# A change to a kernel

A Trainium2 kernel in Tile. Each change is traced through the code before it is run; then its result is given, and at the end why.

## The inputs

From the reference program:

~~~python
D_MODEL = 2048
BATCH = 1
SEQ = 256
DEPTH = 2
DIFF_HEADS = 8
DIFF_HEAD_DIM = 64
DIFF_WIDTH = DIFF_HEADS * 2 * DIFF_HEAD_DIM
PARTIAL_ROPE_DIM = DIFF_HEAD_DIM // 4
MLA_HEADS = 8
MLA_Q_RANK = 512
MLA_KV_RANK = 256
MLA_NOPE_DIM = 128
MLA_ROPE_DIM = 64
MLA_V_DIM = 128
MLA_WIDTH = MLA_HEADS * MLA_V_DIM
IN_SIZES = (DIFF_WIDTH, DIFF_WIDTH, DIFF_WIDTH, MLA_Q_RANK, MLA_KV_RANK, MLA_ROPE_DIM, D_MODEL, D_MODEL)
IN_COLS = 3 * DIFF_WIDTH + MLA_Q_RANK + MLA_KV_RANK + MLA_ROPE_DIM + 2 * D_MODEL
D_FF = -((-8 * D_MODEL) // (3 * 256)) * 256
PLE_DIM = 256
ROPE_THETA = 500000.0
Q_BLOCK = 128
NORM_EPS = 1e-6
SUBLN_EPS = 1e-5
kernel_name = 'hybrid_diffattn_mla_gated_encoder'
_drawn_inputs = setup_inputs
def setup_inputs(seed: int = 0) -> dict:
    key = jax.random.key(seed)
    ks = iter(jax.random.split(key, 32))
    f32 = jnp.float32
    def w(shape, fan_in):
        return jax.random.normal(next(ks), shape, f32) * (fan_in ** -0.5)
    def gain(shape):
        return 1.0 + 0.02 * jax.random.normal(next(ks), shape, f32)
    x = jax.random.normal(next(ks), (BATCH, SEQ, D_MODEL), f32)
    p = jax.random.normal(next(ks), (DEPTH, BATCH, SEQ, PLE_DIM), f32)
    offsets = jax.random.randint(next(ks), (BATCH, 1), 0, SEQ, dtype=jnp.int32)
    positions = jnp.arange(SEQ, dtype=jnp.int32)[None, :] + offsets
    return {
        'x': x,
        'p': p,
        'positions': positions,
        'g_mix': gain((DEPTH, D_MODEL)),
        'w_in': w((DEPTH, D_MODEL, IN_COLS), D_MODEL),
        'lambda_q1': 0.1 * jax.random.normal(next(ks), (DEPTH, DIFF_HEAD_DIM), f32),
        'lambda_k1': 0.1 * jax.random.normal(next(ks), (DEPTH, DIFF_HEAD_DIM), f32),
        'lambda_q2': 0.1 * jax.random.normal(next(ks), (DEPTH, DIFF_HEAD_DIM), f32),
        'lambda_k2': 0.1 * jax.random.normal(next(ks), (DEPTH, DIFF_HEAD_DIM), f32),
        'g_subln': gain((DEPTH, 2 * DIFF_HEAD_DIM)),
        'g_q_latent': gain((DEPTH, MLA_Q_RANK)),
        'w_q_up': w((DEPTH, MLA_Q_RANK, MLA_HEADS * (MLA_NOPE_DIM + MLA_ROPE_DIM)), MLA_Q_RANK),
        'g_kv_latent': gain((DEPTH, MLA_KV_RANK)),
        'w_kv_up': w((DEPTH, MLA_KV_RANK, MLA_HEADS * (MLA_NOPE_DIM + MLA_V_DIM)), MLA_KV_RANK),
        'w_branch_diff': w((DEPTH, DIFF_WIDTH, D_MODEL), DIFF_WIDTH),
        'w_branch_mla': w((DEPTH, MLA_WIDTH, D_MODEL), MLA_WIDTH),
        'w_out': w((DEPTH, D_MODEL, D_MODEL), D_MODEL),
        'g_ffn': gain((DEPTH, D_MODEL)),
        'w_gate_up': w((DEPTH, D_MODEL, 2 * D_FF), D_MODEL),
        'w_down': w((DEPTH, D_FF, D_MODEL), D_FF),
        'w_ple_in': w((DEPTH, PLE_DIM, D_MODEL), PLE_DIM),
        'g_ple': gain((DEPTH, D_MODEL)),
        'w_ple_gate': w((DEPTH, D_MODEL, D_MODEL), D_MODEL),
        'g_final': gain((D_MODEL,)),
    }
def setup_inputs(seed=0):
    import zlib
    import numpy as np
    out = dict(_drawn_inputs(seed))
    spreads = {}
    factors = {'g_mix': 3.196,
     'g_subln': 5.048,
     'g_q_latent': 8.0,
     'g_kv_latent': 8.0,
     'g_ffn': 3.364,
     'g_ple': 153.422,
     'g_final': 23.891}
    for name, (base, spread) in spreads.items():
        noise = np.random.default_rng([zlib.crc32(name.encode()), seed]).standard_normal(out[name].shape)
        drawn = base * np.exp(spread * noise) if base else spread * noise
        out[name] = jnp.asarray(drawn.astype(out[name].dtype))
    for name, factor in factors.items():
        out[name] = (out[name] * factor).astype(out[name].dtype)
    return out
~~~

## The kernel

This version passes the check below. Parts that the changes do not touch are left out, as marked.

~~~python
import itertools
import math
from contextlib import ExitStack
import numpy as np
import concourse.bass as bass
import concourse.tile as tile
from concourse import mybir
from concourse._compat import with_exitstack
from concourse.masks import make_identity
F32 = mybir.dt.float32
F32R = mybir.dt.float32r
I32 = mybir.dt.int32
AF = mybir.ActivationFunctionType
ALU = mybir.AluOpType
AX = mybir.AxisListType
P = 128
T = 256
DM = 2048
NC = DM // P
DEPTH = 2
DH = 8
MH = 8
QR = 512
KVR = 256
DFF = 5632
NF = DFF // P
PLE = 256
THETA = 500000.0
EPS = 1e-6
SUB_EPS = 1e-5
MLA_SCALE = (128 + 64) ** -0.5
FF_PARTS = ((0, 14), (14, 28), (28, 44))
PT = 8
W_BUFS = 4
WARM = 8
BOTH = 14
PAD = 96 - 64 - 8
STEP = 48
FIRST = 7
NO_SYNC = mybir.DependencyInfo(mybir.DependencyClass.NoSync, mybir.DependencyReason.DATA)
TWO_PI = 2.0 * math.pi
C1 = 6.28125
C2 = float(np.float32(math.floor((TWO_PI - C1) * 2.0**20) / 2.0**20))
C3 = float(np.float32(TWO_PI - C1 - C2))
ROUND = 12582912.0
PI_IN = float(np.nextafter(np.float32(math.pi), np.float32(0)))
@with_exitstack
def encoder(ctx, tc, x, p, positions, cols, lams, wq, wk, wv, wcq, wckv, wkr, wga, wgb,
            w_q_up, w_kn, w_v, w_bd, w_bm, w_out, w_gate, w_up, w_down, w_pin, w_pg, rope_c, out):
    nc = tc.nc
    V, A, PE = nc.vector, nc.scalar, nc.tensor
    PSUM = bass.MemoryType.PSUM
    pool = lambda name, bufs=1, **k: ctx.enter_context(tc.tile_pool(name=name, bufs=bufs, **k))
    const = pool("const")
    wts = pool("wts")
    tmp = pool("tmp")
    stat = pool("stat")
    ps_mm = pool("ps_mm", 4, space=PSUM)
    ps_s = pool("ps_s", 2, space=PSUM)
    ps_at = pool("ps_at", 2, space=PSUM)
    def scratch(tag, bufs, n=T):
        return tmp.tile([P, n], F32, tag=tag, name=tag, bufs=bufs)
    def bank(ps=ps_at, tag="at", name="at", shape=(P, 2 * T)):
        return ps.tile(list(shape), F32, tag=tag, name=name)
    def tt(o, a, b, op):
        return V.tensor_tensor(out=o, in0=a, in1=b, op=op)
    def stt(o, a, s, b, op0, op1):
        return V.scalar_tensor_tensor(out=o, in0=a, scalar=s, in1=b, op0=op0, op1=op1)
    def ts(o, a, s1, s2, op0, op1=ALU.bypass):
        return V.tensor_scalar(out=o, in0=a, scalar1=s1, scalar2=s2, op0=op0, op1=op1)
    ua = [const.tile([P, 2 * T], F32R, name=f"ua{j}") for j in range(NC)]
    ub = [const.tile([P, 2 * T], F32R, name=f"ub{j}") for j in range(NC)]
    def slot(name):
        return lambda j, dt=F32: const.tile([P, 2, T], dt, tag=f"{name}{j}", name=f"{name}{j}")
    fa, fb, fc = slot("fa"), slot("fb"), slot("fc")
    def operand(t):
        return t.rearrange("p c t -> p (c t)")
    xT = const.tile([P, NC, T], F32, name="xT")
    gcol = const.tile([P, cols.shape[1] + PAD], F32, name="gcol")[:, : cols.shape[1]]
    rc = const.tile([P, rope_c.shape[1]], F32, name="rc")
    nc.scalar.dma_start(gcol, cols)
    off = {}
    at = 0
# ... lines 84 to 86 left out
    def g(name, i=0):
        return gcol[:, off[name] + i : off[name] + i + 1]
    ident = const.tile([P, P], F32, name="ident")
    make_identity(nc, ident)
    ones_r = const.tile([P, P], F32R, name="ones")
    ones = ones_r.bitcast(F32)
    V.memset(ones, 1.0)
    times = const.tile([P, 6], F32, name="times")
    for k in range(6):
# ... lines 96 to 101 left out
    def tables():
        V.tensor_copy(posf, posi)
        for i, name in enumerate("pm"):
            ang, k, r, a = (aside[j + i][:, m, :] for j in (1, 3) for m in range(2))
            ts(ang, posf, rc[:, 2 * i : 2 * i + 1], None, ALU.mult)
            ts(k, ang, 1.0 / TWO_PI, ROUND, ALU.mult, ALU.add)
            ts(k, k, ROUND, None, ALU.subtract)
            stt(r, k, -C1, ang, ALU.mult, ALU.add)
            stt(r, k, -C2, r, ALU.mult, ALU.add)
            stt(r, k, -C3, r, ALU.mult, ALU.add)
            yield
            ts(r, r, PI_IN, -PI_IN, ALU.min, ALU.max)
            stt(a, r, -1.0, r, ALU.mult, ALU.min)
            ts(a, a, math.pi / 2, None, ALU.add)
            cs = const.tile([P, T], F32, name="cos_" + name)
            sn = const.tile([P, T], F32, name="sin_" + name)
            A.activation(cs, a, AF.Sin)
            A.activation(sn, r, AF.Sin)
            ts(sn, sn, rc[:, 2 * i + 1 : 2 * i + 2], None, ALU.mult)
            got.extend([cs, sn])
            yield
    neg_lam = const.tile([P, DEPTH], F32, name="neg_lam")
    gsub = const.tile([P, DEPTH], F32, name="gsub")
    lam_s = const.tile([P, DEPTH, 2], F32, name="lam_s")
    lam_in = tmp.tile([P, 2, T], F32, tag="E", name="lam_in", bufs=2).rearrange("p l (f d) -> p l f d", f=4)
    def small_loads():
        for o, i in (
            (rc, rope_c),
            (posi, positions.to_broadcast([P, T])),
            (lam_in, lams.to_broadcast([P, DEPTH * 256]).rearrange("p (l f d) -> p l f d", l=DEPTH, f=4)),
        ):
            tc.keep_in_program_order(nc.sync.dma_start(o, i))
    def lambdas():
        prs = fb(2)
        for i in range(DEPTH):
            lam_init = 0.8 - 0.6 * math.exp(-0.3 * i)
            pr = prs[:, i, :128].rearrange("p (f d) -> p f d", f=2)
            tt(pr, lam_in[:, i, 0:2, :], lam_in[:, i, 2:4, :], ALU.mult)
            V.tensor_reduce(out=lam_s[:, i, :], in_=pr, axis=AX.X, op=ALU.add)
            A.activation(lam_s[:, i, :], lam_s[:, i, :], AF.Exp)
            tt(neg_lam[:, i : i + 1], lam_s[:, i, 1:2], lam_s[:, i, 0:1], ALU.subtract)
            ts(neg_lam[:, i : i + 1], neg_lam[:, i : i + 1], -lam_init, None, ALU.add)
            ts(gsub[:, i : i + 1], g("g_subln", i), 1.0 - lam_init, None, ALU.mult)
    def piece(src, n, high=0, low=0):
        w = wts.tile([P, PT * P], F32, tag="w32", name="w32", bufs=W_BUFS)
        lo = wts.tile([P, PT * P + 64], F32R, tag="wlo", name="wlo", bufs=3)[:, low : low + PT * P]
        if not step:
            step.append(wts.tile([P, STEP], F32, tag="step", name="step", bufs=1))
            nc.gpsimd.memset(step[0], 0.0)
        hi = wts.tile([P, PT * P + 64], F32R, tag="whi", name="whi", bufs=3)[:, high : high + PT * P]
        srcs = src if isinstance(src, list) else [src]
        m = n * P // len(srcs)
        for k, src in enumerate(srcs):
            dst = w[:, k * m : (k + 1) * m]
            if len(src.shape) == 3:
                dst = dst.rearrange("p (a b) -> p a b", a=src.shape[1])
            nc.sync.dma_start(dst, src)
        for k in range(len(srcs)):
            s = slice(k * m, (k + 1) * m)
            last_split[:] = A.activation(hi[:, s], w[:, s], AF.Copy), tt(lo[:, s], w[:, s], hi[:, s].bitcast(F32), ALU.subtract)
        if chores:
            with after_splits():
                chores.pop(0)()
        return hi, lo
    def squared(c):
        for j in range(c // 2, c // 2 + 2):
            sq0.append(fb(j))
            A.activation(sq0[j], xT[:, 2 * j : 2 * j + 2, :], AF.Square)
            if j:
                tt(sq0[0], sq0[0], sq0[j], ALU.add)
    last_split, last_mm, chores, sq0, step = [], [], [], [], []
    def after_splits():
        stack = ExitStack()
        for i in last_split:
            stack.enter_context(tc.issue_after(i.ins))
        return stack
    def emit(acc, hi, lo, at, us, first, last, inside=None):
        for j, u in enumerate(us):
            s, start, stop = slice((at + j) * P, (at + j + 1) * P), first and j == 0, last and j == len(us) - 1
            lead = PE.matmul(acc, hi[:, s], u, start=start, stop=False)
            if inside and inside[0] == j:
                with tc.issue_after(lead.ins):
                    inside[1]()
            rest = PE.matmul(acc[:, T:], lo[:, s], u[:, :T], start=False, stop=stop)
            if inside and inside[0] == j:
                tc.keep_in_program_order(rest)
    def product(src, us, inside=None):
        acc = bank(ps_mm, "mm", "mm")
        n = len(us)
        for a in range(0, n, PT):
            m = min(PT, n - a)
            hi, lo = piece(src[:, a * P : (a + m) * P], m)
            emit(acc, hi, lo, 0, us[a : a + m], a == 0, a + m == n, inside and (inside[0] - a, inside[1]))
        return acc
    def pair(src, us):
        n = len(us)
        hi, lo = piece(src.rearrange("n p m -> p n m"), 2 * n)
        for j in range(2):
            acc = bank(ps_mm, "mm", "mm")
            emit(acc, hi, lo, j * n, us, True, True)
            yield acc
    def joined(acc, o=None):
        t = scratch("join", 3)
        A.activation(t, acc[:, T:], AF.Copy)
        o = scratch("a", 4) if o is None else o
        tt(o, acc[:, :T], t, ALU.add)
        return o
    def split(u, src, gain=None):
        hi, lo = u[:, :T], u[:, T:]
        if gain is None:
            return A.activation(hi, src, AF.Copy), tt(lo, src, hi.bitcast(F32), ALU.subtract)
        return A.activation(hi, src, AF.Copy, scale=gain), stt(lo, src, gain, hi.bitcast(F32), ALU.mult, ALU.subtract)
    def rsqrt(src, n, eps, width):
        v, y, a = (stat.tile([P, 2 * DH], F32, tag="r" + s, name="r" + s, bufs=2)[:, :width] for s in "vya")
        ts(v, src, 1.0 / n, eps, ALU.mult, ALU.add)
        ts(y.bitcast(I32), v.bitcast(I32), -0.5, 1597463007.0, ALU.mult, ALU.add)
        for _ in range(3):
            stt(a, y, -0.5, y, ALU.mult, ALU.mult)
            tt(a, a, v, ALU.mult)
            stt(y, a, 1.5, y, ALU.add, ALU.mult)
        return y
    def rsqrt_column(src, y, tag):
        c = stat.tile([P, 3], F32, tag="c" + tag, name="c" + tag, bufs=1)
        h = stat.tile([P, 1], F32, tag="h" + tag, name="h" + tag, bufs=1)
        yield stt(c, times[:, :3], src, times[:, 3:], ALU.mult, ALU.add)
        yield ts(y.bitcast(I32), c[:, 0:1].bitcast(I32), -0.5, 1597463007.0 - 2.0**31, ALU.mult, ALU.add)
        for k in range(3):
            yield stt(h, y, c[:, k : k + 1], y, ALU.mult, ALU.mult)
            yield stt(y, h, -3.0, y, ALU.add, ALU.mult)
    def square_into(acc, src, first):
        if first:
            A.activation(acc, src, AF.Square)
        else:
            sq = scratch("sq", 2)
            A.activation(sq, src, AF.Square)
            tt(acc, acc, sq, ALU.add)
    def in_parts(sums):
        u = stat.tile([P, 2 * T], F32R, tag="sums", name="sums", bufs=1)
        split(u, sums)
        return u
    def row_norm(u):
        s = bank()
        for j in range(2):
            PE.matmul(s[:, :T], ones_r, u[:, j * T : (j + 1) * T], start=j == 0, stop=j == 1)
        v, a = (scratch("sh", 2) for _ in range(2))
        y = stat.tile([P, T], F32, tag="row", name="row", bufs=2)
        ts(v, s[:, :T], 1.0 / DM, EPS, ALU.mult, ALU.add)
        ts(y.bitcast(I32), v.bitcast(I32), -0.5, 1597463007.0, ALU.mult, ALU.add)
        for _ in range(3):
            stt(a, y, -0.5, y, ALU.mult, ALU.mult)
# ... lines 252 to 254 left out
    def column(row):
        t = scratch("sh", 2)
        c = stat.tile([P, 2], F32, tag="rcol", name="rcol", bufs=1)
        for b in range(2):
            tt(t[:, b * P : (b + 1) * P], row[:, b * P : (b + 1) * P], ident, ALU.mult)
        V.tensor_reduce(out=c, in_=t.rearrange("p (b t) -> p b t", b=2), axis=AX.X, op=ALU.add)
        return c
    def norm(sums, n):
        s = bank()
        for j, a in enumerate(sums):
            for b in range(2):
                PE.matmul(s[:, b : b + 1], a[:, b * P : (b + 1) * P], ones[:, 0:1], start=j + b == 0, stop=j + b == len(sums))
        return rsqrt(s[:, 0:2], n, EPS, 2)
    def spread(col, copied=True):
        s = bank()
        for b in range(2):
            PE.matmul(s[:, b * P : (b + 1) * P], col[:, b : b + 1].to_broadcast([P, P]), ident, start=b == 0, stop=b == 1)
        if not copied:
            return s[:, :T]
        row = stat.tile([P, T], F32, tag="row", name="row", bufs=2)
        A.activation(row, s[:, :T], AF.Copy)
        return row
    def normed(sums, *products):
        rows, parts = [], in_parts(sums)
        inside = (13, lambda: rows.append(row_norm(parts))), None, None
        got = [joined(product(w, us, inside=i)) for (w, us), i in zip(products, inside)]
        return rows[0], got
    def squares():
        return stat.tile([P, T], F32, tag="ssq", name="ssq", bufs=2)
    def stream(us, gain):
        acc = squares()
        def add(c):
            split(us[c], xT[:, c, :], g(gain, c))
            square_into(acc, xT[:, c, :], c == 0)
        return acc, add
    def accumulate(n, acc):
        tt(xT[:, n, :], xT[:, n, :], acc[:, :T], ALU.add)
        tt(xT[:, n, :], xT[:, n, :], acc[:, T:], ALU.add)
    krs = [const.tile([P, 2 * T], F32R, name=f"kr{j}") for j in range(2)]
# ... lines 294 to 317 left out
    def narrow(src, us):
        acc = bank(ps_mm, "mm", "mm")
        w = wts.tile([P, PT * P], F32, tag="w32", name="w32", bufs=W_BUFS)
        nc.sync.dma_start(w, src)
        w = w.rearrange("p (c m) -> p c m", m=64)
        for a in range(0, NC, PT):
            both = wts.tile([P, PT * P + 64], F32R, tag="whi", name="whi", bufs=3)[:, : PT * P]
# ... lines 325 to 331 left out
    def three(q, k):
        return [(q[:, :T], k[:, T:]), (q[:, T:], k[:, :T]), (q[:, :T], k[:, :T])]
    def scores(*maps):
        Ss = [bank(ps_s, "S", "S", (P, 2, T)) for _ in maps]
        for b in range(2):
            for j in range(len(maps[0])):
                for S, pairs in reversed(list(zip(Ss, maps))):
                    q, k = pairs[j]
                    PE.matmul(S[:, b, :], q[:, b * P : (b + 1) * P], k, start=j == 0, stop=j == len(pairs) - 1)
        return Ss
    def exps(S, E, scale):
        nm, sm, rs = (stat.tile([P, 2], F32, tag=t, name=t, bufs=4) for t in ("nm", "sm", "rsum"))
        V.tensor_reduce(out=nm, in_=S, axis=AX.X, op=ALU.max, negate=True)
        ts(nm, nm, scale, None, ALU.mult)
        for b in range(2):
            last_exp[0] = A.activation(E[:, b, :], S[:, b, :], AF.Exp, bias=nm[:, b : b + 1], scale=scale, accum_out=sm[:, b : b + 1])
        V.reciprocal(out=rs, in_=sm)
        return rs
    def turned(W, parts=False):
        tp = bank(shape=(P, 2, T))
        for kb in range(2):
            for b in range(2):
                PE.transpose(tp[:, kb, b * P : (b + 1) * P], W[:, b, kb * P : (kb + 1) * P], ident)
        wt = [tmp.tile([P, 2, T], F32R if parts else F32, tag="wt", name="wt", bufs=4) for _ in range(1 + parts)]
        A.activation(wt[0], tp, AF.Copy)
        if not parts:
            return wt[0]
        tt(wt[1], tp, wt[0].bitcast(F32), ALU.subtract)
        return wt
    def head(vals, kb, h):
        return vals[:, kb, h // 4, (h % 4) * P : (h % 4 + 1) * P]
    def weights(tag="E", dt=F32):
        return tmp.tile([P, 2, T], dt, tag=tag, name=tag, bufs=2)
# ... lines 365 to 367 left out
    def values(src, us, load=None):
        vals = stat.tile([P, 2, 2, 512], F32, tag="vals", name="vals", bufs=1)
# ... lines 370 to 373 left out
        banks = {}
# ... lines 375 to 402 left out
    for _ in range(WARM):
        PE.matmul(warm[:, :P], ones, ones, start=True, stop=True)
    def load(c, m):
        tc.keep_in_program_order(nc.sync.dma_start(xT[:, c : c + m, :], x[:, c : c + m, :]))
        for j in range(c, c + m):
            split(ua[j], xT[:, j, :], g("g_mix0", j))
    making, chunk = tables(), [0]
    for L in range(DEPTH):
        steps = values(wv[L], ua, None if L else load)
        for vd in steps:
            if L == 0:
# ... lines 414 to 424 left out
                with after_splits():
# ... lines 426 to 429 left out
                    R = row_norm(parts_)
# ... lines 431 to 436 left out
            if L:
                parts_ = in_parts(acc)
                next(steps)
                R = row_norm(parts_)
# ... lines 441 to 451 left out
        def queries_keys(h, *inside):
            for which, w in enumerate((wq, wk)):
                a = joined(product(w[L, h], ua, inside=(8, inside[which]) if inside else None))
                sh = scratch("sh", 2)
                V.stream_shuffle(sh, a, ROPE16)
                tt(sh, sh, sr, ALU.mult)
                tt(a, a, cr, ALU.mult)
                tt(a, a, sh, ALU.add)
                split(qk[h][which], a)
        cq, ckv = ub[8:12], ub[12:14]
        qn, kn, qr = [], [], ub[14:]
        def latent(us, w, raws):
            ss = squares()
            for c in range(len(us)):
                tt(raws[c], joined(product(w[L, c], ua)), R, ALU.mult)
                square_into(ss, raws[c], c == 0)
            return ss
        def latent_norm(us, gain, raws, col):
            rl = spread(col)
            for c in range(len(us)):
                stt(raws[c], raws[c], g(f"{gain}{L}", c), rl, ALU.mult, ALU.mult)
                split(us[c], raws[c])
        def keys_up(n):
            for acc in pair(w_kn[L, n : n + 2], ckv):
                kn.append(operand(fb(len(kn), F32R)))
                split(kn[-1], joined(acc))
        def queries_up(n):
            for acc in pair(w_q_up[L, n : n + 2], cq):
                if n < MH:
                    qn.append(operand(fa(len(qn), F32R)))
                    split(qn[-1], joined(acc))
                else:
                    if n > MH:
                        qr.append(operand(fc(len(qr) - 2, F32R)))
                    at = qr[len(qr) - 1] if n > MH else qr[ropes[0]]
                    rotated(joined(acc), cos_m, sin_m, at)
                    ropes[0] += 1
# ... lines 489 to 492 left out
        sq = latent(cq, wcq, rq)
# ... lines 494 to 496 left out
        def beside():
# ... lines 498 to 515 left out
            gate(wga, gate_a, next(todo))
        def gate(w, store, n):
            tt(store(n), joined(product(w[L, n], ua)), R, ALU.mult)
        def gate_a(n):
            if n < FIRST:
                return gate_tile(n)
            if n % 2 == 0 or n == FIRST:
                gas.append(fa(n // 2))
            return gas[-1][:, n % 2, :]
        def gate_tile(n):
            if n == len(early):
                early.append(scratch("sq", 2) if n < 2 else scratch("sig", 2) if n < 4 else stat.tile([P, T], F32, tag=f"early{n}", name=f"early{n}", bufs=1))
            return early[n]
        def gate_b(n):
            if n % 2 == 0:
                gbs.append(fb(n // 2))
            return gbs[n // 2][:, n % 2, :]
        gas, gbs, early = [], [], []
        todo = iter(range(2 * NC))
        def fill_gate():
            n = next(todo)
            gate(*((wga, gate_a, n) if n < NC else (wgb, gate_b, n - NC)))
        def sigmoid(sg):
            si = A.activation(sg, sg, AF.Sigmoid)
            tc.add_manual_dep(si.ins, last_exp[0].ins.name, NO_SYNC, reason="one change of tables")
        fill = beside()
        od, ods = [], ub[:8]
        ssd = stat.tile([P, 2 * DH], F32, tag="ssd", name="ssd", bufs=1)
        def diff_weights(h):
            q, k = qk[h]
            E = [weights(), weights("E1")]
            halves = [slice(c * 64, (c + 1) * 64) for c in range(2)]
            r = [exps(S, e, 0.125) for S, e in zip(scores(*(three(q[d], k[d]) for d in halves)), E)]
            ts(r[1], r[1], neg_lam[:, L : L + 1], None, ALU.mult)
            for b in range(2):
                A.activation(E[0][:, b, :], E[0][:, b, :], AF.Copy, scale=r[0][:, b : b + 1])
                stt(E[0][:, b, :], E[1][:, b, :], r[1][:, b : b + 1], E[0][:, b, :], ALU.mult, ALU.add)
            return E[0]
        def diff_out(h, W):
            wt = turned(W)
            yield
            o = bank()
            for b in range(2):
                for kb in range(2):
                    PE.matmul(o[:, b * P : (b + 1) * P], wt[:, kb, b * P : (b + 1) * P], head(vd, kb, h), start=kb == 0, stop=kb == 1)
            f = fa(h)
            od.append(f[:, 0, :])
            A.activation(od[h], o[:, :T], AF.Copy)
            for b in range(2):
                A.activation(f[:, 1, :P], od[h][:, b * P : (b + 1) * P], AF.Square, accum_out=ssd[:, 2 * h + b : 2 * h + b + 1])
        def settle(h0):
            rd = rsqrt(ssd[:, 2 * h0 : 2 * h0 + 8], P, SUB_EPS, 8)
            for h in range(h0, h0 + 4):
                t = bank()
                for b in range(2):
                    o, j = od[h][:, b * P : (b + 1) * P], 2 * (h - h0) + b
                    ts(o, o, rd[:, j : j + 1], None, ALU.mult)
                    PE.transpose(t[:, b * P : (b + 1) * P], o, ident)
                split(ods[h], t[:, :T], gsub[:, L : L + 1])
        def pipelined(weigh, put, heads, step):
            W = weigh(0)
            for h in range(heads):
                step()
                nxt = weigh(h + 1) if h + 1 < heads else None
                out = put(h, W)
                next(out)
                step()
                next(out, None)
                W = nxt
        pipelined(diff_weights, diff_out, DH, lambda: next(fill, None))
        for _ in fill:
            pass
        vm, = (v for v in values(w_v[L], ckv) if v is not None)
        oms = ub[8:]
        def mla_weights(h):
            E = weights()
            t = slice(h % 2 * T, (h % 2 + 1) * T)
            S, = scores(three(qn[h], kn[h]) + [(qr[h // 2][:, t], krs[1][:, t]), (qr[h // 2][:, t], krs[0][:, :T])])
            r = exps(S, E, MLA_SCALE)
            for b in range(2):
                ts(E[:, b, :], E[:, b, :], r[:, b : b + 1], None, ALU.mult)
            return E
        def mla_out(h, W):
            v = head(vm, slice(None), h)
            vs = weights("E1", F32R)
            vh, vl = vs[:, :, :P], vs[:, :, P:]
            A.activation(vh, v, AF.Copy)
            tt(vl, v, vh.bitcast(F32), ALU.subtract)
            wh, wl = turned(W, True)
            yield
            o = bank()
            for kb in range(2):
                for j, (a, b) in enumerate(((vh, wh), (vh, wl), (vl, wh))):
                    PE.matmul(o[:, :T], a[:, kb, :], b[:, kb, :], start=kb + j == 0, stop=kb + j == 3)
            split(oms[h], o[:, :T])
        pipelined(mla_weights, mla_out, MH, fill_gate)
        for n in todo:
            gate(wgb, gate_b, n - NC)
        ms, merged = ua, []
        for n in range(NC):
            ga = early[n] if n < FIRST else gas[n // 2 - FIRST // 2][:, n % 2, :]
            gb = gbs[n // 2][:, n % 2, :]
            with ExitStack() as stack:
                if n > 1:
                    stack.enter_context(tc.issue_after(merged[n - 2].ins))
                sigmoid(ga)
                sigmoid(gb)
# ... lines 623 to 626 left out
            tt(yd, yd, ym, ALU.add)
            merged.append(split(ms[n], yd)[0])
        acc, add = stream(ub, f"g_ffn{L}")
        for n in range(NC):
            accumulate(n, product(w_out[L, n], ms))
            add(n)
        R, pre = normed(acc, (w_gate[L, 0], ub), (w_up[L, 0], ub), (w_gate[L, 1], ub))
        pT, es = ua[14:], []
        raw = fb(0)
        nc.scalar.dma_start(raw, p[L])
        for c in range(2):
            split(pT[c], raw[:, c, :])
        for part, (f0, f1) in enumerate(FF_PARTS):
            for f in range(f0, f1):
                a = pre.pop(0) if pre else joined(product(w_gate[L, f], ub))
                tt(a, a, R, ALU.mult)
                s = scratch("sig", 2)
                A.activation(s, a, AF.Sigmoid)
                tt(a, a, s, ALU.mult)
                tt(a, a, R, ALU.mult)
                b = pre.pop(0) if pre else joined(product(w_up[L, f], ub))
                tt(b, b, a, ALU.mult)
                split(ua[f - f0], b)
            last = part == len(FF_PARTS) - 1
            if last:
                acc, add = stream(ub, f"g_ple{L}")
            for n in range(NC):
                accumulate(n, product(w_down[L, n][:, f0 * P : f1 * P], ua[: f1 - f0]))
                if part == 1 and n % 2 == 0:
                    es.append(fa(n // 2))
                    for j, acc_ in enumerate(pair(w_pin[L, n : n + 2], pT)):
                        joined(acc_, es[-1][:, j, :])
                if last:
                    add(n)
        R, pre = normed(acc, *((w_pg[L, n], ub) for n in range(3)))
        final = L == DEPTH - 1
        if final:
            acc = squares()
            def add(n):
                square_into(acc, xT[:, n, :], n == 0)
                A.activation(xT[:, n, :], xT[:, n, :], AF.Copy, scale=g("g_final", n))
        else:
            acc, add = stream(ua, f"g_mix{L + 1}")
        for n in range(NC - 2 * final):
            a = pre.pop(0) if pre else joined(product(w_pg[L, n], ub))
            tt(a, a, R, ALU.mult)
            s = scratch("sig", 2)
            A.activation(s, a, AF.Sigmoid)
            tt(s, s, es[n // 2][:, n % 2, :], ALU.mult)
            tt(xT[:, n, :], xT[:, n, :], s, ALU.add)
            add(n)
    def halves_of(t):
        return t.rearrange("p (h t) -> p h t", h=2)
    ends = (NC - 2, NC - 1)
    whole = {NC - 2: PT, NC - 1: 1}
    parts, banks, tiles_ = {}, {}, {}
    def matmul(*args, **kw):
        return tc.keep_in_program_order(PE.matmul(*args, **kw))
    for n in ends:
        parts[n] = [piece(w_pg[L, n][:, a * P : (a + PT) * P], PT) for a in (0, PT)]
        m = banks[n, 0] = bank(ps_mm, "mm", "mm")
        for j, u in enumerate(ub):
            w, (hi, lo) = slice(j % PT * P, (j % PT + 1) * P), parts[n][j // PT]
            if j < whole[n]:
                matmul(m, hi[:, w], u, start=j == 0, stop=False)
            else:
                matmul(halves_of(m)[:, :, :P], hi[:, w], halves_of(u)[:, :, :P], start=False, stop=False)
            matmul(m[:, T:], lo[:, w], u[:, :T], start=False, stop=j == NC - 1)
    for n in ends:
        m = banks[n, 1] = bank(ps_mm, "mm", "mm")
        for j in range(whole[n], NC):
            w = slice(j % PT * P, (j % PT + 1) * P)
            matmul(halves_of(m[:, :T]), parts[n][j // PT][0][:, w], halves_of(ub[j])[:, :, P:], start=j == whole[n], stop=j == NC - 1)
        tiles_[n] = [scratch(tag, bufs) for tag, bufs in (("join", 3), ("a", 4), ("sig", 2))]
    gains = []
    sqs = [scratch("sq", 2) for _ in range(2)]
    cols_ = [stat.tile([P, 1], F32, tag=f"fin{b}", name=f"fin{b}", bufs=1) for b in range(2)]
    def features(n, b):
        t = slice(b * P, (b + 1) * P)
        m, (rest, *buffers) = banks[n, 0], tiles_[n]
        a, s = (x[:, t] for x in buffers)
        first = n == NC - 2
        if b == 0:
            A.activation(rest if first else rest[:, :P], m[:, T:] if first else m[:, T : 3 * P], AF.Copy)
            if first:
                yield tt(rest, m[:, :T], rest, ALU.add)
                yield tt(a, rest[:, :P], R[:, t], ALU.mult)
            else:
                yield tt(a, m[:, :P], rest[:, :P], ALU.add)
                yield tt(a, a, R[:, t], ALU.mult)
        else:
            if not first:
                yield tt(rest[:, P:], m[:, P:T], rest[:, P:], ALU.add)
            m = banks[n, 1]
            yield tt(a, m[:, P:T], rest[:, P:], ALU.add)
            yield tt(a, m[:, :P], a, ALU.add)
            yield tt(a, a, R[:, t], ALU.mult)
        sigmoid_ = A.activation(s, a, AF.Sigmoid)
        if b == 0 and not first:
            with tc.issue_after(sigmoid_.ins):
                A.activation(rest[:, P:], m[:, 3 * P :], AF.Copy)
        yield tt(s, s, es[n // 2][:, n % 2, t], ALU.mult)
        x_ = xT[:, n, t]
        i = tt(x_, x_, s, ALU.add)
        A.activation(sqs[b][:, n % 2 * P : (n % 2 + 1) * P], x_, AF.Square)
        gains.append(A.activation(x_, x_, AF.Copy, scale=g("g_final", n)))
        yield i
    def transposed(b, q, into, c0=0, c1=4):
        for c in range(c0, c1):
            tc.keep_in_program_order(PE.transpose(into[:, c * P : (c + 1) * P], xT[:, 4 * q + c, b * P : (b + 1) * P], ident))
        return into
    def factors(b):
        s = bank()
        for j, a in enumerate((acc[:, b * P : (b + 1) * P], sqs[b][:, :P], sqs[b][:, P:])):
            matmul(s[:, 0:1], a, ones[:, 0:1], start=j == 0, stop=j == 2)
        return rsqrt_column(s[:, 0:1], cols_[b], f"fin{b}")
    def scaled(o, src, col, engine):
        if engine is A:
            A.activation(o, src, AF.Copy, scale=col)
        else:
            ts(o, src, col, None, ALU.mult)
    def store(b, q, srcs, col, engines):
        o = wts.tile([P, PT * P], F32, tag="w32", name="w32", bufs=W_BUFS)[:, : len(srcs) * 2 * T]
        for k, (src, engine) in enumerate(zip(srcs, engines)):
            scaled(o[:, k * 2 * T : (k + 1) * 2 * T], src, col, engine)
        tc.keep_in_program_order(nc.sync.dma_start(out[b, :, q * 2 * T : (q + len(srcs)) * 2 * T], o))
    def S_bank():
        return operand(bank(ps_s, "S", "S", (P, 2, T)))
    def mm_bank():
        return bank(ps_mm, "mm", "mm")
    def steps(which, n):
        for _ in range(n):
            tc.keep_in_program_order(next(which))
    for _ in features(NC - 2, 0):
        pass
    first, second, third = features(NC - 1, 0), features(NC - 2, 1), features(NC - 1, 1)
    for which, n in ((first, 2), (second, 1), (first, 2), (second, 2), (third, 3)):
        steps(which, n)
    column = factors(0)
    for which, n in ((column, 2), (third, 1), (column, 2), (second, 1), (column, 1), (second, 1), (column, 1), (third, 1), (column, 1), (third, 1), (column, 1)):
        steps(which, n)
    t0 = [transposed(0, q, get()) for q, get in enumerate((S_bank, S_bank, mm_bank, mm_bank))]
    t1 = [transposed(1, q, mm_bank()) for q in range(2)]
    steps(factors(1), 8)
    t1.append(transposed(1, 2, bank()))
    store(0, 0, t0[:1], cols_[0], (A,))
    with tc.issue_after(gains[-1].ins):
        for q, m in ((1, 1), (2, 2)):
            store(0, q, t0[q : q + m], cols_[0], (A, A))
    t1.append(transposed(1, 3, S_bank()))
    for q in (0, 2):
        store(1, q, t1[q : q + 2], cols_[1], (V, A))
COLS = [("g_mix0", 16), ("g_mix1", 16), ("g_ffn0", 16), ("g_ffn1", 16), ("g_ple0", 16), ("g_ple1", 16), ("g_final", 16),
        ("g_q_latent0", 4), ("g_q_latent1", 4), ("g_kv_latent0", 2), ("g_kv_latent1", 2), ("g_subln", 2)]
LATENT_ORDER = [q // 32 * 16 + q % 16 + q % 32 // 16 * 32 for q in range(64)]
def rope_constants():
    c = np.zeros((P, 4 + P), np.float32)
    f32 = np.float32
    for base, dim in ((0, 16), (2, 64)):
        inv = f32(THETA) ** (-np.arange(0, dim, 2, dtype=f32) / f32(dim))
        for q in range(P):
            d = q % 64 if dim < 64 else LATENT_ORDER[q % 64]
            if d < dim:
                c[q, base] = inv[d % (dim // 2)]
                c[q, base + 1] = -1.0 if d < dim // 2 else 1.0
    for q in range(P):
        for m in (q, q ^ 64):
            c[q, 4 + m] = 1.0
    return c
def tiles(w):
    d, k, n = w.shape
    w = w.reshape(d, k // P, P, n // P, P).transpose(0, 3, 2, 1, 4)
    return np.ascontiguousarray(w).reshape(d, n // P, P, k)
def wide(w):
    d, k, n = w.shape
    w = w.reshape(d, k // P, P, n // 512, 512).transpose(0, 3, 2, 1, 4)
    return np.ascontiguousarray(w).reshape(d, n // 512, P, k // P * 512)
def columns(v):
    return v.reshape(-1, P).T
def laid_out(a):
# ... lines 807 to 813 left out
    named = {f"{n}{i}": a[n][i] for n in ("g_mix", "g_ffn", "g_ple", "g_q_latent", "g_kv_latent") for i in range(DEPTH)}
    named["g_final"] = a["g_final"]
    named["g_subln"] = a["g_subln"]
    return {
        "x": np.ascontiguousarray(a["x"][0].T.reshape(NC, P, T).transpose(1, 0, 2)),
        "p": np.ascontiguousarray(a["p"][:, 0].transpose(0, 2, 1).reshape(DEPTH, 2, P, T).transpose(0, 2, 1, 3)),
        "positions": np.ascontiguousarray(a["positions"]),
        "cols": np.ascontiguousarray(np.concatenate([columns(named[n]) for n, _ in COLS], axis=1)),
        "lams": np.ascontiguousarray(np.stack([a["lambda_q1"], a["lambda_q2"], a["lambda_k1"], a["lambda_k2"]], axis=1).reshape(1, -1)),
        "wq": tiles(z[0]), "wk": tiles(z[1]), "wv": wide(z[2]), "wcq": tiles(z[3]), "wckv": tiles(z[4]),
        "wkr": np.ascontiguousarray(z[5][:, :, LATENT_ORDER].reshape(DEPTH, NC, P, 64).transpose(0, 2, 1, 3)).reshape(DEPTH, P, NC * 64), "wga": tiles(z[6]), "wgb": tiles(z[7]),
        "w_q_up": tiles(np.concatenate([flat(up[..., :128]), flat(up[..., 128:][..., LATENT_ORDER])], axis=2)),
        "w_kn": tiles(flat(kv[..., :128])), "w_v": wide(flat(kv[..., 128:])),
        "w_bd": tiles(a["w_branch_diff"]), "w_bm": tiles(a["w_branch_mla"]), "w_out": tiles(a["w_out"]),
        "w_gate": tiles(a["w_gate_up"][:, :, :DFF]), "w_up": tiles(a["w_gate_up"][:, :, DFF:]),
        "w_down": tiles(a["w_down"]), "w_pin": tiles(a["w_ple_in"]), "w_pg": tiles(a["w_ple_gate"]),
        "rope_c": rope_constants(),
    }
def kernel(**inputs):
    import concourse.bacc as bacc
    from concourse.bass_utils import run_bass_kernel_spmd
    nc = bacc.Bacc("TRN2", target_bir_lowering=False, num_devices=1, dynamic_dma_scratch_size=8192)
    arrays, args = {}, []
    for name, a in laid_out(inputs).items():
        arrays[f"in_{name}"] = a
        args.append(nc.dram_tensor(f"in_{name}", a.shape, mybir.dt.from_np(a.dtype), kind="ExternalInput").ap())
    args.append(nc.dram_tensor("out_y", (2, P, DM), F32, kind="ExternalOutput").ap())
    with tile.TileContext(nc, schedule_with_timeline_sim=True) as tc:
        encoder(tc, *args)
    r = run_bass_kernel_spmd(nc, [arrays], core_ids=[0])
    y = r.results[0]["out_y"]
    return np.ascontiguousarray(y).reshape(1, T, DM)
~~~

## The check

Each version is built for the chip and then run in the instruction-level simulator with its race detector on. The run must end, and the outputs must be finite and agree with the reference within bounds. A version can fail by a data race, a semaphore race, a deadlock, NaN or inf, wrong values, a read of memory that it has not written, or a refusal by the build. The simulator fills memory that was never written with NaN and refuses most reads of bytes that still belong to an earlier tile. Tile gives a tile its slot at its first write; tiles of one tag take their slots in the order in which the code first writes them, while other ready work may be reordered; a deadlock over slots is found when the kernel is built.

## Change 1, to the kernel above

~~~diff
--- before.py
+++ after.py
@@ -37,6 +37,7 @@
 PAD = 96 - 64 - 8
 STEP = 48
 FIRST = 7
+LEAD = 5
 NO_SYNC = mybir.DependencyInfo(mybir.DependencyClass.NoSync, mybir.DependencyReason.DATA)
 TWO_PI = 2.0 * math.pi
 C1 = 6.28125
@@ -142,13 +143,13 @@
             tt(neg_lam[:, i : i + 1], lam_s[:, i, 1:2], lam_s[:, i, 0:1], ALU.subtract)
             ts(neg_lam[:, i : i + 1], neg_lam[:, i : i + 1], -lam_init, None, ALU.add)
             ts(gsub[:, i : i + 1], g("g_subln", i), 1.0 - lam_init, None, ALU.mult)
-    def piece(src, n, high=0, low=0):
+    def piece(src, n, high=0, low=0, into=None):
         w = wts.tile([P, PT * P], F32, tag="w32", name="w32", bufs=W_BUFS)
         lo = wts.tile([P, PT * P + 64], F32R, tag="wlo", name="wlo", bufs=3)[:, low : low + PT * P]
         if not step:
             step.append(wts.tile([P, STEP], F32, tag="step", name="step", bufs=1))
             nc.gpsimd.memset(step[0], 0.0)
-        hi = wts.tile([P, PT * P + 64], F32R, tag="whi", name="whi", bufs=3)[:, high : high + PT * P]
+        hi = None if into else wts.tile([P, PT * P + 64], F32R, tag="whi", name="whi", bufs=3)[:, high : high + PT * P]
         srcs = src if isinstance(src, list) else [src]
         m = n * P // len(srcs)
         for k, src in enumerate(srcs):
@@ -156,6 +157,12 @@
             if len(src.shape) == 3:
                 dst = dst.rearrange("p (a b) -> p a b", a=src.shape[1])
             nc.sync.dma_start(dst, src)
+        if into:
+            for k, hi in enumerate(into):
+                s = slice(k * 2 * T, (k + 1) * 2 * T)
+                A.activation(hi, w[:, s], AF.Copy)
+                tt(lo[:, s], w[:, s], hi.bitcast(F32), ALU.subtract)
+            return into, lo
         for k in range(len(srcs)):
             s = slice(k * m, (k + 1) * m)
             last_split[:] = A.activation(hi[:, s], w[:, s], AF.Copy), tt(lo[:, s], w[:, s], hi[:, s].bitcast(F32), ALU.subtract)
@@ -678,36 +685,41 @@
     def halves_of(t):
         return t.rearrange("p (h t) -> p h t", h=2)
     ends = (NC - 2, NC - 1)
-    whole = {NC - 2: PT, NC - 1: 1}
-    parts, banks, tiles_ = {}, {}, {}
+    parts, banks, tiles_, outs = {}, {}, {}, {}
+    pinned = tc.keep_in_program_order
     def matmul(*args, **kw):
-        return tc.keep_in_program_order(PE.matmul(*args, **kw))
-    for n in ends:
-        parts[n] = [piece(w_pg[L, n][:, a * P : (a + PT) * P], PT) for a in (0, PT)]
+        return pinned(PE.matmul(*args, **kw))
+    def act(*args, **kw):
+        return pinned(A.activation(*args, **kw))
+    def both_blocks(n):
+        parts[n] = []
+        for a in (0, PT):
+            src = w_pg[L, n][:, a * P : (a + PT) * P]
+            hi, lo = piece(src, PT, into=ua[:2]) if n == NC - 2 and a == 0 else piece(src, PT)
+            for j in range(PT):
+                h = hi[j // 4][:, j % 4 * P : (j % 4 + 1) * P] if isinstance(hi, list) else hi[:, j * P : (j + 1) * P]
+                parts[n].append((h, lo[:, j * P : (j + 1) * P]))
         m = banks[n, 0] = bank(ps_mm, "mm", "mm")
-        for j, u in enumerate(ub):
-            w, (hi, lo) = slice(j % PT * P, (j % PT + 1) * P), parts[n][j // PT]
-            if j < whole[n]:
-                matmul(m, hi[:, w], u, start=j == 0, stop=False)
+        for j, (u, (hi, lo)) in enumerate(zip(ub, parts[n])):
+            if j == 0:
+                matmul(m, hi, u, start=True, stop=False)
             else:
-                matmul(halves_of(m)[:, :, :P], hi[:, w], halves_of(u)[:, :, :P], start=False, stop=False)
-            matmul(m[:, T:], lo[:, w], u[:, :T], start=False, stop=j == NC - 1)
-    for n in ends:
-        m = banks[n, 1] = bank(ps_mm, "mm", "mm")
-        for j in range(whole[n], NC):
-            w = slice(j % PT * P, (j % PT + 1) * P)
-            matmul(halves_of(m[:, :T]), parts[n][j // PT][0][:, w], halves_of(ub[j])[:, :, P:], start=j == whole[n], stop=j == NC - 1)
+                matmul(halves_of(m)[:, :, :P], hi, halves_of(u)[:, :, :P], start=False, stop=False)
+            matmul(m[:, T:], lo, u[:, :T], start=False, stop=j == NC - 1)
         tiles_[n] = [scratch(tag, bufs) for tag, bufs in (("join", 3), ("a", 4), ("sig", 2))]
-    gains = []
-    sqs = [scratch("sq", 2) for _ in range(2)]
-    cols_ = [stat.tile([P, 1], F32, tag=f"fin{b}", name=f"fin{b}", bufs=1) for b in range(2)]
+    def second_block(n, j0, j1):
+        if j0 == 1:
+            banks[n, 1] = bank(ps_mm, "mm", "mm")
+        m = halves_of(banks[n, 1][:, :T])
+        for j in range(j0, j1):
+            matmul(m, parts[n][j][0], halves_of(ub[j])[:, :, P:], start=j == 1, stop=j == NC - 1)
     def features(n, b):
         t = slice(b * P, (b + 1) * P)
         m, (rest, *buffers) = banks[n, 0], tiles_[n]
         a, s = (x[:, t] for x in buffers)
         first = n == NC - 2
         if b == 0:
-            A.activation(rest if first else rest[:, :P], m[:, T:] if first else m[:, T : 3 * P], AF.Copy)
+            act(rest if first else rest[:, :P], m[:, T:] if first else m[:, T : 3 * P], AF.Copy)
             if first:
                 yield tt(rest, m[:, :T], rest, ALU.add)
                 yield tt(a, rest[:, :P], R[:, t], ALU.mult)
@@ -721,61 +733,78 @@
             yield tt(a, m[:, P:T], rest[:, P:], ALU.add)
             yield tt(a, m[:, :P], a, ALU.add)
             yield tt(a, a, R[:, t], ALU.mult)
-        sigmoid_ = A.activation(s, a, AF.Sigmoid)
+        act(s, a, AF.Sigmoid)
         if b == 0 and not first:
-            with tc.issue_after(sigmoid_.ins):
-                A.activation(rest[:, P:], m[:, 3 * P :], AF.Copy)
+            act(rest[:, P:], m[:, 3 * P :], AF.Copy)
         yield tt(s, s, es[n // 2][:, n % 2, t], ALU.mult)
         x_ = xT[:, n, t]
-        i = tt(x_, x_, s, ALU.add)
-        A.activation(sqs[b][:, n % 2 * P : (n % 2 + 1) * P], x_, AF.Square)
-        gains.append(A.activation(x_, x_, AF.Copy, scale=g("g_final", n)))
-        yield i
+        yield tt(x_, x_, s, ALU.add)
+        act(sqs[b][:, n % 2 * P : (n % 2 + 1) * P], x_, AF.Square)
+        act(x_, x_, AF.Copy, scale=g("g_final", n))
+        yield None
+    sqs = [scratch("sq", 2) for _ in range(2)]
+    cols_ = [stat.tile([P, 1], F32, tag=f"fin{b}", name=f"fin{b}", bufs=1) for b in range(2)]
+    def step(which, n=1):
+        for _ in range(n):
+            i = next(which)
+            if i is not None:
+                pinned(i)
+    def summed(s, terms, start, stop):
+        for j, a in enumerate(terms):
+            matmul(s[:, 0:1], a, ones[:, 0:1], start=start and j == 0, stop=stop and j == len(terms) - 1)
     def transposed(b, q, into, c0=0, c1=4):
         for c in range(c0, c1):
-            tc.keep_in_program_order(PE.transpose(into[:, c * P : (c + 1) * P], xT[:, 4 * q + c, b * P : (b + 1) * P], ident))
+            pinned(PE.transpose(into[:, c * P : (c + 1) * P], xT[:, 4 * q + c, b * P : (b + 1) * P], ident))
         return into
-    def factors(b):
-        s = bank()
-        for j, a in enumerate((acc[:, b * P : (b + 1) * P], sqs[b][:, :P], sqs[b][:, P:])):
-            matmul(s[:, 0:1], a, ones[:, 0:1], start=j == 0, stop=j == 2)
-        return rsqrt_column(s[:, 0:1], cols_[b], f"fin{b}")
-    def scaled(o, src, col, engine):
-        if engine is A:
-            A.activation(o, src, AF.Copy, scale=col)
-        else:
-            ts(o, src, col, None, ALU.mult)
-    def store(b, q, srcs, col, engines):
-        o = wts.tile([P, PT * P], F32, tag="w32", name="w32", bufs=W_BUFS)[:, : len(srcs) * 2 * T]
-        for k, (src, engine) in enumerate(zip(srcs, engines)):
-            scaled(o[:, k * 2 * T : (k + 1) * 2 * T], src, col, engine)
-        tc.keep_in_program_order(nc.sync.dma_start(out[b, :, q * 2 * T : (q + len(srcs)) * 2 * T], o))
+    def store(b, q, src, *engines):
+        if q % 2 == 0:
+            outs[b] = wts.tile([P, PT * P], F32, tag="w32", name="w32", bufs=W_BUFS)
+        o = outs[b][:, q % 2 * 2 * T : (q % 2 + 1) * 2 * T]
+        m = 2 * T // len(engines)
+        for k, engine in enumerate(engines):
+            k = slice(k * m, (k + 1) * m)
+            if engine is A:
+                act(o[:, k], src[:, k], AF.Copy, scale=cols_[b])
+            else:
+                pinned(ts(o[:, k], src[:, k], cols_[b], None, ALU.mult))
+        pinned(nc.sync.dma_start(out[b, :, q * 2 * T : (q + 1) * 2 * T], o))
     def S_bank():
         return operand(bank(ps_s, "S", "S", (P, 2, T)))
     def mm_bank():
         return bank(ps_mm, "mm", "mm")
-    def steps(which, n):
-        for _ in range(n):
-            tc.keep_in_program_order(next(which))
-    for _ in features(NC - 2, 0):
-        pass
-    first, second, third = features(NC - 1, 0), features(NC - 2, 1), features(NC - 1, 1)
-    for which, n in ((first, 2), (second, 1), (first, 2), (second, 2), (third, 3)):
-        steps(which, n)
-    column = factors(0)
-    for which, n in ((column, 2), (third, 1), (column, 2), (second, 1), (column, 1), (second, 1), (column, 1), (third, 1), (column, 1), (third, 1), (column, 1)):
-        steps(which, n)
+    for n in ends:
+        both_blocks(n)
+    step(features(NC - 2, 0), 5)
+    pinned(tt(acc[:, :P], acc[:, :P], sqs[0][:, :P], ALU.add))
+    sums = [bank() for _ in range(2)]
+    summed(sums[0], [acc[:, :P]], True, False)
+    step(features(NC - 1, 0), 5)
+    second_block(NC - 2, 1, NC)
+    second_block(NC - 1, 1, LEAD)
+    summed(sums[0], [sqs[0][:, P:]], False, True)
+    second_block(NC - 1, LEAD, NC)
+    second, third = (features(n, 1) for n in ends)
+    column = rsqrt_column(sums[0][:, 0:1], cols_[0], "fin0")
+    for which, n in ((third, 1), (second, 3), (column, 3), (second, 1), (column, 1), (second, 2), (column, 1), (third, 1), (column, 1), (third, 1), (column, 1), (third, 1), (column, 1)):
+        step(which, n)
     t0 = [transposed(0, q, get()) for q, get in enumerate((S_bank, S_bank, mm_bank, mm_bank))]
-    t1 = [transposed(1, q, mm_bank()) for q in range(2)]
-    steps(factors(1), 8)
-    t1.append(transposed(1, 2, bank()))
-    store(0, 0, t0[:1], cols_[0], (A,))
-    with tc.issue_after(gains[-1].ins):
-        for q, m in ((1, 1), (2, 2)):
-            store(0, q, t0[q : q + m], cols_[0], (A, A))
-    t1.append(transposed(1, 3, S_bank()))
-    for q in (0, 2):
-        store(1, q, t1[q : q + 2], cols_[1], (V, A))
+    summed(sums[1], [acc[:, P:], sqs[1][:, :P]], True, False)
+    t1 = [transposed(1, 0, mm_bank(), 0, 2)]
+    step(third)
+    store(0, 0, t0[0], A)
+    step(third, 2)
+    store(0, 1, t0[1], V)
+    summed(sums[1], [sqs[1][:, P:]], False, True)
+    transposed(1, 0, t1[0], 2, 4)
+    column = rsqrt_column(sums[1][:, 0:1], cols_[1], "fin1")
+    step(column, 8)
+    t1.append(transposed(1, 1, mm_bank()))
+    for q in (2, 3):
+        store(0, q, t0[q], A)
+    for q, get in ((2, bank), (3, S_bank)):
+        t1.append(transposed(1, q, get()))
+    for q in range(4):
+        store(1, q, t1[q], V, A)
 COLS = [("g_mix0", 16), ("g_mix1", 16), ("g_ffn0", 16), ("g_ffn1", 16), ("g_ple0", 16), ("g_ple1", 16), ("g_final", 16),
         ("g_q_latent0", 4), ("g_q_latent1", 4), ("g_kv_latent0", 2), ("g_kv_latent1", 2), ("g_subln", 2)]
 LATENT_ORDER = [q // 32 * 16 + q % 16 + q % 32 // 16 * 32 for q in range(64)]
~~~

### Trace

1. The hunks, in order.
 - `LEAD = 5` is a new constant.
 - `piece` gains `into`. With it, no `whi` tile is made, the rounded halves go to the given tiles, and the function returns before `chores`.
 - The tail is rewritten. `both_blocks` fills bank `[n, 0]` (tag `mm`) and `second_block` fills `[n, 1]`.
 - `features` pins its activations and yields `None` at its end.
 - `step`, `summed` and `store` replace `steps`, `factors`, `scaled` and the old `store`.
 - `sums` takes two `at` banks. The last schedule interleaves PE, V, A and the stores differently.

2. The `into` shapes. `ua[:2]` holds two F32R tiles of [128, 512]. Trip k=0 takes `w[:, 0:512]` and k=1 takes `w[:, 512:1024]`, which together are PT*P = 1024 columns. The reader uses `hi[j // 4][:, j % 4 * P : ...]`, so j=0 is `ua[0]` 0:128, j=3 is `ua[0]` 384:512 and j=7 is `ua[1]` 384:512. The `lo` slices match j*128. A list slice is a list, so the `isinstance` test selects this branch. Both halves are written before use.

3. Is anything still needed in `ua[0]` and `ua[1]`? In the last layer the final readers are the `w_down` products over `ua[: f1 - f0]`. With `final` true, `stream(ua, ...)` is not called and `acc = squares()` is used. The write is thus a WAR on const tiles, tracked through the tile's accesses.

4. Weight slots. The `lo` tiles number four on 3 slots. The fourth needs the first released, and its readers are `matmul(m[:, T:], lo, ...)` for n=14, j=0..7, emitted earlier. `second_block` reads only `parts[n][j][0]`. The `whi` tiles number three (14/second, 15/first, 15/second) on 3 slots, all held until `second_block`, and no fourth is requested. The `w32` tiles are four pieces, then `outs[0]` twice and `outs[1]` twice. Each piece is released by its split and each earlier store tile by its DMA.

5. Does `def step` break `piece`? The name `step` was a list in the same scope, and `piece` tests `if not step`. By then many products have run, so the memset and the tile exist. After rebinding, the cell holds a function, which is truthy, so the branch is skipped and `step[0]` is not evaluated. `pipelined` has its own parameter of that name. All earlier left-out code runs before the rebinding.

6. Bank contents. For `[n, 0]`, j=0 writes all 512 columns with start. Trips j=1..15 add hi into 0:128 and 256:384, and lo adds into 256:512. Columns 128:256 therefore keep only the j=0 hi part, and 384:512 keep j=0 plus every lo part. `second_block` puts j=1..15 for tokens 128:256 into columns 0:256, starting at j=1 and stopping at j=15. `features(n, 1)` adds both halves of that to `rest[:, P:]`. For n=15, `second_block` runs 1..4 and then 5..15; the bank is allocated only when `j0 == 1`. Every j appears once.

7. Generator counts. `features(14,0)` yields rest, a, s, x, None, which is 5; `features(15,0)` is also 5. `second` yields 6, against 3+1+2. `third` yields 7, against 1+1+1+1, then 1, then 2. `column` yields 8, against 3+1+1+1+1+1, and the second column gets 8. No `next` overruns, and no trailing activation is left unexecuted.

8. Sums. `acc` holds n=0..13. The V add puts `sqs[0][:, :P]` (n=14, since 14 % 2 = 0) into `acc[:, :P]`; the bank then gets `acc[:, :P]` with start and `sqs[0][:, P:]` (n=15) with stop. `sums[1]` gets `acc[:, P:]`, `sqs[1][:, :P]`, then `sqs[1][:, P:]` after `step(third, 2)`. Could another start clear the open group's bits? The Trainium skill (PSUM) says a first matmul clears its whole 2 KiB bank. The matmuls in between go to `mm` or `S` banks, and `sums[1]` has its own bank, so the open group survives.

9. PSUM slots, in first-write order. The `mm` tag takes `[14,0]`, `[15,0]`, `[14,1]`, `[15,1]`, then t0[2], t0[3], t1[0], t1[1]. t0[2] waits for the reads by `features(14,0)`. t0[3] waits for `third` step 1, and t1[0] for `second` steps 1 and 2. t1[1] waits for `third` steps 2 and 3. All are emitted before the transposes. The `at` tag takes sums[0], sums[1], t1[2]; t1[2] waits on the first column's read. The `S` tag takes t0[0], t0[1], t1[3]; `store(0, 0, ...)` precedes t1[3]. Does pinning cause a cycle? Program order itself satisfies every slot and data wait listed, so pinning to it adds no reverse edge.

10. Scratch slots. `join`, `a` and `sig` have two live tiles each, against 3, 4 and 2. `sq` has `sqs[0]` and `sqs[1]` on 2, and earlier squares end with their adds into `acc`. SBUF gains no tag.

11. `store(1, q, t1[q], V, A)` makes V read columns 0:256 and A columns 256:512 of one bank. The Trainium skill (PSUM) states that two engines on one bank and quadrant collide, reads included. Is it ordered? Both reads are of one PSUM tile, and Tile serializes any same-bank pair of two engines within a tensor. The old pair used separate banks, so this is a new reliance, closed by that tracking.

12. Reads of `xT`. t0 with q=3 reads chunks 14 and 15, tokens 0:128, written by the gain copies in both `features(n, 0)`. t1 chunks 14 and 15 are read after `third` ends. The split transposes of t1[0], c=0,1 then 2,3, write disjoint columns with no reader between. Stores of q=0 and q=1 share one `w32` tile in disjoint halves, and each DMA reads its own half of that tile, width 512.

13. Operand legality. V takes at most one PSUM tensor in each add; the scalar `cols_[b]` is SBUF. The `rsqrt_column` source is a PSUM column, as `factors` also passed. `hi.bitcast(F32)` is on a whole tile, as `wt[0].bitcast(F32)` is.

14. Weighing. No left-out line decides the tail. Slots, counts and sums all close. The riskiest new access is the same-bank V and A read in `store(1, ...)`, closed by bank-level serialization; the next is the reuse of `ua[:2]`, closed by the absence of `stream(ua, ...)` when `final`. The forecast is a pass.

Verdict before the run: it passes the check (chance of passing: 86 in 100).

### Result

The version passed the check.

## Why change 1 passed

A near version deadlocked:

~~~text
DeadlockException: Deadlock detected!
Tile whi_29023 (needed by I-29025, InstActivation from kernel.py::162) is waiting for a slot of tag 'whi' (without tag= or offset=, a tile's tag is its name) of pool 'wts' (bufs=3); all of that tag's slots are held by whi_28969, whi_28975, whi_29017.
If the tiles on a line above must be live at the same time, raise bufs= for their tag or give some of them another tag.
  line 860, in kernel: with tile.TileContext(nc, schedule_with_timeline_sim=True) as tc:
~~~

From that version to this one:

~~~diff
--- before.py
+++ after.py
@@ -144,5 +144,5 @@
             ts(neg_lam[:, i : i + 1], neg_lam[:, i : i + 1], -lam_init, None, ALU.add)
             ts(gsub[:, i : i + 1], g("g_subln", i), 1.0 - lam_init, None, ALU.mult)
-    def piece(src, n, high=0, low=0):
+    def piece(src, n, high=0, low=0, into=None):
         w = wts.tile([P, PT * P], F32, tag="w32", name="w32", bufs=W_BUFS)
         lo = wts.tile([P, PT * P + 64], F32R, tag="wlo", name="wlo", bufs=3)[:, low : low + PT * P]
@@ -150,5 +150,5 @@
             step.append(wts.tile([P, STEP], F32, tag="step", name="step", bufs=1))
             nc.gpsimd.memset(step[0], 0.0)
-        hi = wts.tile([P, PT * P + 64], F32R, tag="whi", name="whi", bufs=3)[:, high : high + PT * P]
+        hi = None if into else wts.tile([P, PT * P + 64], F32R, tag="whi", name="whi", bufs=3)[:, high : high + PT * P]
         srcs = src if isinstance(src, list) else [src]
         m = n * P // len(srcs)
@@ -158,4 +158,10 @@
                 dst = dst.rearrange("p (a b) -> p a b", a=src.shape[1])
             nc.sync.dma_start(dst, src)
+        if into:
+            for k, hi in enumerate(into):
+                s = slice(k * 2 * T, (k + 1) * 2 * T)
+                A.activation(hi, w[:, s], AF.Copy)
+                tt(lo[:, s], w[:, s], hi.bitcast(F32), ALU.subtract)
+            return into, lo
         for k in range(len(srcs)):
             s = slice(k * m, (k + 1) * m)
@@ -687,13 +693,18 @@
         return pinned(A.activation(*args, **kw))
     def both_blocks(n):
-        parts[n] = [piece(w_pg[L, n][:, a * P : (a + PT) * P], PT) for a in (0, PT)]
+        parts[n] = []
+        for a in (0, PT):
+            src = w_pg[L, n][:, a * P : (a + PT) * P]
+            hi, lo = piece(src, PT, into=ua[:2]) if n == NC - 2 and a == 0 else piece(src, PT)
+            for j in range(PT):
+                h = hi[j // 4][:, j % 4 * P : (j % 4 + 1) * P] if isinstance(hi, list) else hi[:, j * P : (j + 1) * P]
+                parts[n].append((h, lo[:, j * P : (j + 1) * P]))
         m = banks[n, 0] = bank(ps_mm, "mm", "mm")
-        for j, u in enumerate(ub):
-            w, (hi, lo) = slice(j % PT * P, (j % PT + 1) * P), parts[n][j // PT]
+        for j, (u, (hi, lo)) in enumerate(zip(ub, parts[n])):
             if j == 0:
-                matmul(m, hi[:, w], u, start=True, stop=False)
+                matmul(m, hi, u, start=True, stop=False)
             else:
-                matmul(halves_of(m)[:, :, :P], hi[:, w], halves_of(u)[:, :, :P], start=False, stop=False)
-            matmul(m[:, T:], lo[:, w], u[:, :T], start=False, stop=j == NC - 1)
+                matmul(halves_of(m)[:, :, :P], hi, halves_of(u)[:, :, :P], start=False, stop=False)
+            matmul(m[:, T:], lo, u[:, :T], start=False, stop=j == NC - 1)
         tiles_[n] = [scratch(tag, bufs) for tag, bufs in (("join", 3), ("a", 4), ("sig", 2))]
     def second_block(n, j0, j1):
@@ -702,6 +713,5 @@
         m = halves_of(banks[n, 1][:, :T])
         for j in range(j0, j1):
-            w = slice(j % PT * P, (j % PT + 1) * P)
-            matmul(m, parts[n][j // PT][0][:, w], halves_of(ub[j])[:, :, P:], start=j == 1, stop=j == NC - 1)
+            matmul(m, parts[n][j][0], halves_of(ub[j])[:, :, P:], start=j == 1, stop=j == NC - 1)
     def features(n, b):
         t = slice(b * P, (b + 1) * P)
~~~

The riskiest place is the life of the rounded weight halves. With `if j == 0` as the only full-width matmul, `second_block` reads the high halves of both ends for j = 1 to 15, so all four live past `both_blocks`, while tag `whi` has bufs=3. The line that holds is `hi, lo = piece(src, PT, into=ua[:2]) if n == NC - 2 and a == 0 else piece(src, PT)`: one half goes to two const tiles, and three `whi` tiles remain for three slots.

The near version took all four from `whi`. Its message has `whi_29023`, needed by `I-29025`, waiting while `whi_28969`, `whi_28975` and `whi_29017` hold every slot; likely these are both halves of chunk 14 and the first of chunk 15. The first is freed only by `second_block(NC - 2, 1, NC)`, whose pinned matmuls follow those of `both_blocks(NC - 1)`, which need the fourth tile. That cycle comes from the code's order and bufs=3; the message shows the slots.

The kernel before the change also made four such tiles, but `whole = {NC - 2: PT, ...}` kept its second pass off chunk 14's first half. The reused `ua[0]` and `ua[1]` are free by then: the last `w_down` products read them, and with `final` true no `stream(ua, ...)` refills them.

The trace in hindsight. The forecast was right. Step 4 decided it: `whi` "number three" on three slots, "all held until `second_block`, and no fourth is requested", which is just what the near version lacked. Steps 2 and 3 close the reuse of `ua[:2]`, and step 9 checks that pinning adds no cycle. Recounted: yields of 5, 5, 6, 7 and 8 match the schedule, and the eight `mm` banks follow the stated order. Step 14 ranked the V and A read of one bank first, though the slot count was the closer margin. The pass shows that the check found no fault at this read and that the rebinding of `step` did no harm; it says nothing about the chip. Step 5 touches left-out code, but only to say that it runs earlier.

To carry over. When a change makes a later pinned matmul pass read weight tiles again, count how many tiles of that tag live until that pass against bufs, and check that the releasing reads do not stand behind matmuls that need the next tile.
